# A change to a kernel

A Trainium2 kernel in raw Bass for eight cores. Each change is traced through the code before it is run; then its result is given, and at the end why.

## The inputs

From the reference program:

~~~python
D_MODEL = 1024
BATCH = 8
SEQ = 4096
DEPTH = 1
DEC_BATCH = 32
DEC_SEQ = 64
CHUNK = 64
D_MIX = 2 * D_MODEL
D_A = D_MIX // 2
GMLP_HEADS = 8
GMLP_HEAD_DIM = D_A // GMLP_HEADS
GMLP_CHUNK = 128
D_B = D_MIX - D_A
SSM_HEAD_DIM = 64
SSM_HEADS = D_B // SSM_HEAD_DIM
SSM_GROUPS = 2
SSM_STATE = 128
GN = SSM_GROUPS * SSM_STATE
CONV_W = 4
CONV_DIM = D_B + 2 * GN
SSD_CHUNK = CHUNK
D_IN_PROJ = 3 * D_A + D_B + CONV_DIM + SSM_HEADS
SPLITS = (D_A, 2 * D_A, 3 * D_A, 3 * D_A + D_B, 3 * D_A + D_B + CONV_DIM)
EPS = 1e-5
def setup_inputs(seed: int = 0) -> dict:
    key = jax.random.key(seed)
    ks = jax.random.split(key, 20)
    nrm = jax.random.normal
    dt0 = jnp.exp(jax.random.uniform(ks[12], (DEPTH, SSM_HEADS)) * (np.log(0.1) - np.log(0.001)) + np.log(0.001))
    return {
        "x_prompt": nrm(ks[0], (BATCH, SEQ, D_MODEL), jnp.float32),
        "x_sample": nrm(ks[1], (DEC_BATCH, DEC_SEQ, D_MODEL), jnp.float32),
        "state_ssm": 0.1 * nrm(ks[2], (DEPTH, DEC_BATCH, SSM_HEADS, SSM_HEAD_DIM, SSM_STATE), jnp.float32),
        "state_conv": nrm(ks[3], (DEPTH, DEC_BATCH, CONV_W - 1, CONV_DIM), jnp.float32),
        "norm_in_w": 1.0 + 0.02 * nrm(ks[4], (DEPTH, D_MODEL), jnp.float32),
        "w_in": nrm(ks[5], (DEPTH, D_MODEL, D_IN_PROJ), jnp.float32) * D_MODEL ** -0.5,
        "gmlp_ln_w": 1.0 + 0.02 * nrm(ks[6], (DEPTH, D_A), jnp.float32),
        "gmlp_ln_b": 0.02 * nrm(ks[7], (DEPTH, D_A), jnp.float32),
        "gmlp_ws": nrm(ks[8], (DEPTH, GMLP_HEADS, GMLP_CHUNK, GMLP_CHUNK), jnp.float32) * GMLP_CHUNK ** -0.5,
        "gmlp_bs": 1.0 + 0.02 * nrm(ks[9], (DEPTH, GMLP_HEADS, GMLP_CHUNK), jnp.float32),
        "conv_w": nrm(ks[10], (DEPTH, CONV_W, CONV_DIM), jnp.float32) * CONV_W ** -0.5,
        "conv_b": 0.02 * nrm(ks[11], (DEPTH, CONV_DIM), jnp.float32),
        "dt_bias": dt0 + jnp.log(-jnp.expm1(-dt0)),
        "a_log": jnp.log(jax.random.uniform(ks[13], (DEPTH, SSM_HEADS), minval=1.0, maxval=16.0)),
        "d_skip": 1.0 + 0.02 * nrm(ks[14], (DEPTH, SSM_HEADS), jnp.float32),
        "ssm_norm_w": 1.0 + 0.02 * nrm(ks[15], (DEPTH, D_B), jnp.float32),
        "w_out": nrm(ks[16], (DEPTH, D_MIX, D_MODEL), jnp.float32) * D_MIX ** -0.5,
        "norm_f_w": 1.0 + 0.02 * nrm(ks[17], (D_MODEL,), jnp.float32),
    }
~~~

## The kernel

This version passes the check below. Parts that the changes do not touch are left out, as marked.

~~~python
import contextlib
import numpy as np
import concourse.bass as bass
import concourse.mybir as mybir
from concourse.bass_utils import run_bass_kernel_spmd
F32 = mybir.dt.float32
BF16 = mybir.dt.bfloat16
AF = mybir.ActivationFunctionType
ALU = mybir.AluOpType
AX = mybir.AxisListType
D = 1024
SEQ = 4096
# ... lines 13 to 18 left out
NB = 9
# ... lines 20 to 23 left out
    def __init__(self, nc, es, name, step=1):
        self.h = es.enter_context(nc.semaphore("s_" + name))
        self.step = step
        self.n = 0
    def inc(self, ins):
        ins.then_inc(self.h, self.step)
        self.n += self.step
        return self.n
# ... lines 32 to 35 left out
    def wait_ge(self, sem, v):
        if v > self.seen.get(sem, 0):
            self.eng.wait_ge(sem.h, v)
            self.seen[sem] = v
def v3(ap, inner):
    return ap.rearrange("p (a b) -> p a b", b=inner)
def ntok(m):
    return 512 if m < 8 else 256
def ntil(m):
    return 4 if m < 8 else 2
def build_nc():
    nc = bass.Bass("TRN2", target_bir_lowering=False)
    def din(name, shape):
        return nc.dram_tensor(name, list(shape), F32, kind="ExternalInput").ap()
    def dout(name, shape):
        return nc.dram_tensor(name, list(shape), F32, kind="ExternalOutput").ap()
# ... lines 52 to 55 left out
    nin = din("norm_in_w", (D,))
# ... lines 57 to 59 left out
    gws = din("gmlp_ws", (8, 128, 128))
    gbs = din("gmlp_bs", (8, 128))
    cvw = din("conv_w", (4, CONV))
    cvb = din("conv_b", (CONV,))
    dtb = din("dt_bias", (16,))
    alog = din("a_log", (16,))
    dsk = din("d_skip", (16,))
    snw = din("ssm_norm_w", (D,))
    w_out = din("w_out", (2048, D))
    nfw = din("norm_f_w", (D,))
    yp = dout("yp", (SEQ, D))
    ys = dout("ys", (NS, TS, D)).rearrange("b t d -> (b t) d")
    ossm_p = dout("ossm_p", (1024, 128))
    oconv_p = dout("oconv_p", (3, CONV))
    ossm_s = dout("ossm_s", (NS, 1024, 128))
# ... lines 75 to 80 stand in the diff
    rd = nc.dram_tensor("rd", [NTILES, 2, RDW], BF16).ap()
    wod = nc.dram_tensor("wod", [16, 128, D], BF16).ap()
# ... lines 83 to 87 left out
    with es:
        def sb(name, shape, dt, scope=None):
            return (scope or es).enter_context(nc.sbuf_tensor(name, list(shape), dt))
        def sem(name, step=1):
            return Sem(nc, es, name, step)
        Wz = sb("Wz", (128, 8, D), BF16)
        Wv = sb("Wv", (128, 8, D + 16), BF16)
        xT = [sb("xT%d" % i, (128, 8, 512), BF16) for i in range(2)]
        identF = sb("identF", (128, 128), F32)
        identB = sb("identB", (128, 128), BF16)
        triF = sb("triF", (128, 128), F32)
        triS = sb("triS", (128, 128), F32)
        onesF = sb("onesF", (128, 128), F32)
# ... lines 101 to 103 left out
        cst = sb("cst", (128, 128), F32)
# ... lines 105 to 107 left out
        dtr = sb("dtr", (128, 64), F32)
        sp1 = sb("sp1", (128, 64), F32)
        dtv = sb("dtv", (128, 64), F32)
        dtc = sb("dtc", (128, 64), F32)
        dA = sb("dA", (128, 64), F32)
        lnd = sb("lnd", (128, 64), F32)
        acu = sb("acu", (128, 64), F32)
        tot = sb("tot", (128, 64), F32)
        totq = sb("totq", (128, 64), F32)
        Gt = sb("Gt", (128, 64), F32)
# ... lines 118 to 124 stand in the diff
        dsk_pp = cst[:, 16:24]
        a_bc = cst[:, 24:40]
        dtb_bc = cst[:, 40:56]
        epsc = cst[:, 56:57]
        mh = cst[0:64, 57:58]
        ml = cst[0:64, 58:59]
        t1 = cst[0:64, 59:60]
        cwb = cst[:, 64:124].rearrange("p (b k) -> p b k", k=5)
        def ps(name):
            return es.enter_context(nc.psum_tensor(name, [128, 1024], F32))
        R0, R1, R2, MO = ps("R0"), ps("R1"), ps("R2"), ps("MO")
# ... lines 136 to 141 left out
        hb = [sb("hb%d" % i, (128, D), BF16, esA) for i in range(2)]
        nin_bc = sb("nin_bc", (128, D), F32, esA)
# ... lines 144 to 148 left out
        onesS = sb("onesS", (128, 128), F32, esA)
# ... lines 150 to 160 left out
        esP = contextlib.ExitStack()
# ... lines 162 to 167 stand in the diff
        RmF = sb("RmF", (64, 16), F32, esP)
        tmpm = sb("tmpm", (64, 16), F32, esP)
        WS = [sb("WS%d" % i, (128, 8, 256), F32, esP)[:] for i in range(2)]
        WS += [Wz[:].rearrange("p k n -> p (k n)").bitcast(F32)[:, q * 2048:(q + 1) * 2048].rearrange("p (k n) -> p k n", n=256) for q in range(2)]
        ld_rows = sem("ld_rows", 16)
        ld_mixw = sem("ld_mixw", 16)
        ld_bc = sem("ld_bc", 16)
        pool_pro = sem("pool_pro")
# ... lines 176 to 182 stand in the diff
        wcA_ready = sem("wcA_ready")
        wcP_ready = sem("wcP_ready")
        xTt_full = sem("xTt_full")
        xTt_ready = sem("xTt_ready")
# ... lines 187 to 192 left out
        st_h = [sem("st_h%d" % i, 16) for i in range(2)]
        ld_xT = [sem("ld_xT%d" % i, 16) for i in range(2)]
        st_act = [sem("st_act%d" % i, 16) for i in range(3)]
        st_aT = [sem("st_aT%d" % i, 16) for i in range(4)]
        st_zero = sem("st_zero", 16)
        st_ag = sem("st_ag", 16)
        ld_stg = sem("ld_stg", 16)
        st_stb = sem("st_stb", 16)
        ld_ln = sem("ld_ln", 16)
        st_ov = sem("st_ov", 16)
        st_cv = sem("st_cv", 16)
        act_own = sem("act_own")
        dve_own = sem("dve_own")
# ... lines 206 to 208 left out
        h_ready = sem("h_ready")
        dt_full = sem("dt_full")
        dtr_ready = sem("dtr_ready")
        sp_ready = sem("sp_ready")
        dA_ready = sem("dA_ready")
# ... lines 214 to 219 left out
        ag_ready = sem("ag_ready")
# ... lines 221 to 232 left out
        mx_ready = sem("mx_ready")
        aT_ready = sem("aT_ready")
# ... lines 235 to 251 left out
        pe, act, dve, pool, sp = Eng(nc.tensor), Eng(nc.scalar), Eng(nc.vector), Eng(nc.gpsimd), Eng(nc.sync)
# ... lines 253 to 258 left out
        def act_squares(m, i):
# ... lines 260 to 262 left out
            act.wait_ge(h_ready, max(0, 4 * (m - 2) + i + 1) if m >= 2 else 0)
            sq_done.inc(nc.scalar.activation(out=junk[:], in_=XF[:, i, :], func=AF.Square,
                                             accum_out=ss[:, (m % 2) * 4 + i:(m % 2) * 4 + i + 1]))
        def act_rx(m):
            c, n = (m % 2) * 4, ntil(m)
            act.wait_ge(sq_done, 4 * m + n)
            act.wait_ge(h_ready, max(0, 4 * (m - 1)))
# ... lines 270 to 272 left out
        def dve_h(m, i):
# ... lines 274 to 283 stand in the diff
            for i in range(ntil(m)):
                sp_hrow(m, i)
            sp_hT(m)
        def sp_hrow(m, i):
            t = 4 * m + i
            sp.wait_ge(h_ready, t + 1)
            st_h[t % 2].inc(nc.sync.dma_start(out=hd[t * 128:(t + 1) * 128, :], in_=hb[t % 2][:]))
            if m + 1 < NB and i < ntil(m + 1):
                ld_x[i].inc(nc.sync.dma_start(out=XF[:, i, :], in_=xin(4 * (m + 1) + i)))
# ... lines 293 to 316 stand in the diff
            ld_ws[1].inc(nc.sync.dma_start(out=WS[1], in_=w3[:, :, OG:OG + 256]))
# ... lines 318 to 322 left out
            def step(ins):
                pool.wait_ge(pool_pro, pool_pro.inc(ins))
# ... lines 325 to 369 left out
        def pool_later(m):
            if m == 0:
                pool.wait_ge(wcA_ready, 2)
                pool.wait_ge(wcP_ready, 1)
# ... lines 374 to 417 stand in the diff
                pe.wait_ge(h_ready, i + 1)
                pe.wait_ge(xTt_ready, max(0, i - 1))
                for k in range(8):
# ... lines 421 to 426 stand in the diff
                    ins = nc.tensor.matmul(R1[q:q + 64, h * 128 + q:h * 128 + q + 64], lhsT=Wst[0:64, h, 0:64], rhs=identF[0:64, 0:64],
                                           start=True, stop=True)
            pe_pro.inc(ins)
            pe.wait_ge(dve_pro, DVE_ROWS)
            for b in range(2):
                ins = nc.tensor.matmul(MO[:, b * 512:(b + 1) * 512], lhsT=onesF[:], rhs=WmF[:, 4 * b:4 * b + 4, :], start=True, stop=True)
            pe_pro.inc(ins)
        def dve_setup():
            def step(ins):
# ... lines 436 to 444 stand in the diff
            step(nc.vector.tensor_copy(out=cwb, in_=turned[:, :, 0:5]))
            step(nc.vector.tensor_copy(out=halo_s[:], in_=turned[:, :, 5:17]))
            assert dve_pro.n == DVE_ROWS
            for c in range(2):
                dve.wait_ge(ld_ws[c], 16)
                wcD_ready.inc(nc.vector.tensor_copy(out=Wv[:, :, c * 256:(c + 1) * 256], in_=WS[c]))
# ... lines 451 to 457 stand in the diff
            assert dve_pro.n == DVE_CC
# ... lines 459 to 464 stand in the diff
            dve.wait_ge(act_pro, 3)
            step(nc.vector.tensor_scalar(out=a_bc, in0=a_bc, scalar1=-1.0, scalar2=None, op0=ALU.mult))
            for j in range(8):
                step(nc.vector.tensor_scalar(out=diagD[:, j, :], in0=identF[:], scalar1=dsk_pp[:, j:j + 1], scalar2=None, op0=ALU.mult))
            dve.wait_ge(ld_ws[0], 32)
# ... lines 470 to 477 stand in the diff
                m, n = m - 1, n + 36
            v = 2 * ntil(m)
# ... lines 480 to 485 left out
        def pe_project():
            for m in range(NB):
                n, T = ntil(m), ntok(m)
# ... lines 489 to 500 left out
                if m == 0:
                    pe.wait_ge(xTt_ready, 4)
# ... lines 503 to 506 left out
                    pe.wait_ge(dve_pro, DVE_CC)
                else:
                    pe.wait_ge(ld_xT[m % 2], 16 * ((m + 1) // 2))
                for i in range(n):
                    wait_ring(2 * i)
                    wait_ring(2 * i + 1)
                    if i == 0 and m > 0:
                        pe.wait_ge(mx_ready, 8 * m - 1)
                    va, vb = ring[(2 * i) % 6], ring[(2 * i + 1) % 6]
                    for kk in range(8):
                        lh = X[:, kk, i * 128:(i + 1) * 128]
                        nc.tensor.matmul(va, lhsT=lh, rhs=Wv[:, kk, 0:512], start=(kk == 0), stop=(kk == 7))
                        ins = nc.tensor.matmul(vb, lhsT=lh, rhs=Wv[:, kk, 512:1024], start=(kk == 0), stop=(kk == 7))
                        dins = nc.tensor.matmul(MO[:, i * 16:(i + 1) * 16], lhsT=lh, rhs=Wv[:, kk, 1024:1040],
                                                start=(kk == 0), stop=(kk == 7))
                        if kk == 7:
                            v_full.inc(ins)
                            if i == n - 1:
                                dt_full.inc(dins)
                    if m > 0 and i == 0:
                        pe_actot(m - 1)
                for h in range(8):
# ... lines 529 to 531 left out
                    if m > 0 and h == 0:
                        pe_agT(m - 1)
                    block(k + 2, Wu, h, (ld_wu[h // 2], 16) if h > 1 else (wcP_ready, 1), u_full)
                    pe.wait_ge(xhat_ready, 4 * m + n)
                    if h == 0:
                        pe.wait_ge(dtr_ready, m + 1)
                    elif h == 1:
                        pe.wait_ge(ag_ready, m)
                    pe.wait_ge(mx_ready, max(0, 8 * m + h - 1))
                    W = WmT if m < 8 else WmTs
                    for i in range(n):
                        ins = nc.tensor.matmul(MO[:, (h % 2) * 512 + i * 128:(h % 2) * 512 + (i + 1) * 128],
                                               lhsT=xhat[:, i, h * 128:(h + 1) * 128], rhs=W[:, h, :], start=True, stop=True)
                    mix_full.inc(ins)
                for c in range(8, 12):
                    block(2 * n + 16 + c, Wx, c, (ld_wx[c // 2], 16), x_full)
            for q, (tl, w) in enumerate(((tailp, 3), (tails, 12))):
                for c in range(12):
# ... lines 550 to 553 left out
                    ins = nc.tensor.matmul(ring[kk][0:w, (c % 4) * 128:(c % 4 + 1) * 128], lhsT=tl[:, c, :], rhs=identF[:],
# ... lines 555 to 557 left out
        def pe_actot(m):
            n = 16 * ntil(m)
            pe.wait_ge(dA_ready, m + 1)
            pe.wait_ge(mx_ready, 8 * m + 8)
            nc.tensor.matmul(MO[:, 512:512 + n], lhsT=(triF if m < 8 else triS)[:], rhs=dA[:, 0:n], start=True, stop=True)
            ins = nc.tensor.matmul(MO[:, 576:576 + n], lhsT=(onesF if m < 8 else onesS)[:], rhs=dA[:, 0:n], start=True, stop=True)
            if m == 8:
                for q in range(4):
                    ps0 = 64 * (q % 2)
                    c0 = (q // 2) * 16 + (640 if q % 2 == 0 else 128)
                    ins = nc.tensor.matmul(MO[:, c0:c0 + 16], lhsT=onesF[ps0:ps0 + 64, :],
                                           rhs=dA[ps0:ps0 + 64, (q // 2) * 16:(q // 2 + 1) * 16], start=True, stop=True)
            actot_full.inc(ins)
        def pe_agT(m):
            pe.wait_ge(AG_ready, m + 1)
            for i in range(ntil(m)):
                ins = nc.tensor.matmul(MO[0:64, 512 + i * 128:512 + (i + 1) * 128], lhsT=AG4[:, i, :], rhs=identF[:],
                                       start=True, stop=True)
            agT_full.inc(ins)
        def act_lnd(m):
            n = 16 * ntil(m)
            act.wait_ge(dA_ready, m + 1)
            act.wait_ge(AG_ready, m)
            lnd_ready.inc(nc.scalar.activation(out=lnd[:, 0:n], in_=dtc[:, 0:n], func=AF.Ln))
        def act_dec(m):
            n = ntil(m)
            act.wait_ge(warg_ready, m + 1)
            nc.scalar.activation(out=wdec[:, 4 * m:4 * m + n, :], in_=v3(warg[:, 0:16 * n], 16), func=AF.Exp)
            if m < 8:
                dec_ready.inc(nc.scalar.activation(out=cdp[:, 4 * m:4 * m + 4, :], in_=v3(tot[:], 16), func=AF.Exp))
            else:
                dec_ready.inc(nc.scalar.activation(out=cds[:], in_=v3(totq[:], 16), func=AF.Exp))
# ... lines 590 to 596 stand in the diff
                    act_rx(m + 1)
                if m > 0:
                    act_lnd(m - 1)
                for i in range(n):
                    t = 4 * m + i
                    b = t % 2
                    R = (R0, R1, R2)[i % 3]
# ... lines 604 to 607 left out
                    if m == 8:
                        act.wait_ge(h_ready, 34)
# ... lines 610 to 614 left out
                act.wait_ge(dtr_ready, m + 1)
                act.wait_ge(act_own, act_own.inc(nc.scalar.activation(out=sp1[:, 0:16 * n], in_=sp1[:, 0:16 * n], func=AF.Exp)))
                sp_ready.inc(nc.scalar.activation(out=sp1[:, 0:16 * n], in_=sp1[:, 0:16 * n], func=AF.Ln, bias=1.0))
                def conv_in(c):
                    k = 2 * n + (3 * c if c < 8 else 16 + c)
                    P = ring[k % 6][:, 0:T]
# ... lines 621 to 636 left out
                for h in range(8):
# ... lines 638 to 649 left out
                    if m > 0 and h % 2 == 1 and m + 2 < NB and h // 2 < ntil(m + 2):
# ... lines 651 to 657 left out
        def dve_decay(m):
            n = ntil(m)
            w = 16 * n
            dve.wait_ge(actot_full, m + 1)
            dve.wait_ge(AG_ready, m)
            dve.wait_ge(dec_ready, m)
            nc.vector.tensor_copy(out=acu[:, 0:w], in_=MO[:, 512:512 + w])
            if m == 8:
                q4 = totq[:].rearrange("p (a b h) -> p a b h", b=2, h=16)
                nc.vector.tensor_copy(out=q4[:, :, 0, :], in_=v3(MO[:, 640:672], 16))
                nc.vector.tensor_copy(out=q4[:, :, 1, :], in_=v3(MO[:, 128:160], 16))
            dve.wait_ge(dve_own, dve_own.inc(nc.vector.tensor_copy(out=tot[:, 0:w], in_=MO[:, 576:576 + w])))
            dve.wait_ge(agT_full, m)
            nc.vector.tensor_copy(out=AG4[:, 0:n, 0:32].rearrange("p a (r h) -> p a r h", h=16),
                                  in_=v3(acu[:, 0:w], 16).unsqueeze(2).to_broadcast([128, n, 2, 16]))
            dve.wait_ge(lnd_ready, m + 1)
            dve.wait_ge(dve_own, dve_own.inc(nc.vector.tensor_tensor(out=Gt[:, 0:w], in0=lnd[:, 0:w], in1=acu[:, 0:w], op=ALU.subtract)))
            AG_ready.inc(nc.vector.tensor_copy(out=AG4[:, 0:n, 32:64].rearrange("p a (r h) -> p a r h", h=16),
                                               in_=v3(Gt[:, 0:w], 16).unsqueeze(2).to_broadcast([128, n, 2, 16])))
            warg_ready.inc(nc.vector.tensor_tensor(out=warg[:, 0:w], in0=Gt[:, 0:w], in1=tot[:, 0:w], op=ALU.add))
        def dve_split(m):
# ... lines 679 to 691 stand in the diff
                    t = 4 * m + i
                    b = t % 2
                    R = (R0, R1, R2)[i % 3]
# ... lines 695 to 700 left out
                    dve.wait_ge(dve_own, dve_own.inc(nc.vector.bn_stats(out=bnst[b][:, 6:12], in_=R[:, 512:1024])))
                    bn_ready.inc(nc.vector.bn_aggr(out=mv[b], in_=bnst[b]))
# ... lines 703 to 717 stand in the diff
                        A = acc[:, c % 3, 0:T]
                    else:
                        A = v3(acc[:, c % 3, 0:T], 64)
                    for k in range(3):
                        src = raw[:, c, k:k + T] if m < 8 else raws[:, c, :, k:k + 64]
                        ins = nc.vector.scalar_tensor_tensor(out=A, in0=src, scalar=cwb[:, c, k:k + 1], in1=A, op0=ALU.mult, op1=ALU.add)
                        if k < 2:
                            dve.wait_ge(dve_own, dve_own.inc(ins))
                    conv_done.inc(ins)
                for h in range(8):
# ... lines 728 to 733 left out
                    if h == 1:
                        dve.wait_ge(sp_ready, m + 1)
                        dve.wait_ge(lnd_ready, m)
                        dve.wait_ge(dve_own, dve_own.inc(nc.vector.scalar_tensor_tensor(out=dtv[:, 0:w], in0=dtr[:, 0:w], scalar=0.0,
# ... lines 738 to 740 left out
                        dA_ready.inc(nc.vector.tensor_tensor(out=v3(dA[:, 0:w], 16), in0=v3(dtv[:, 0:w], 16),
                                                             in1=a_bc.unsqueeze(1).to_broadcast([128, n, 16]), op=ALU.mult))
                    if h == 3 and m < 8:
                        dve.wait_ge(ld_stg, 16 * (m + 1))
                        dve.wait_ge(st_stb, 16 * m)
                        stb_ready.inc(nc.vector.tensor_scalar(out=stb[:], in0=stg[:], scalar1=snw_pp[:, m:m + 1], scalar2=None, op0=ALU.mult))
                    dve.wait_ge(u_full, 8 * m + h + 1)
                    dve.wait_ge(sg_ready, 8 * m + h + 1)
                    dve.wait_ge(aT_ready, max(0, 8 * m + h - 1))
                    ug_ready.inc(nc.vector.tensor_tensor(out=ug[h % 2][:, 0:T], in0=ring[(k + 2) % 6][:, 0:T], in1=sg[h % 2][:, 0:T], op=ALU.mult))
                    dve.wait_ge(mix_full, 8 * m + h + 1)
                    Pm = MO[:, (h % 2) * 512:(h % 2) * 512 + T]
                    if m < 8:
                        o3, p3, c3 = v3(mx[:, h % 2, 0:T], 128), v3(Pm, 128), Cc[:, h, :].unsqueeze(1).to_broadcast([128, 4, 128])
                    else:
                        o3, p3, c3 = v3(mx[:, h % 2, 0:T], 64), v3(Pm, 64), Cc[:, h, 0:64].unsqueeze(1).to_broadcast([128, 4, 64])
                    mx_ready.inc(nc.vector.scalar_tensor_tensor(out=o3, in0=p3, scalar=lnw_pp[:, h:h + 1], in1=c3, op0=ALU.mult, op1=ALU.add))
# ... lines 758 to 766 left out
        def pool_project():
# ... lines 768 to 774 stand in the diff
                if m > 0:
# ... lines 776 to 780 left out
                if m == 8:
                    for i in range(2):
                        pool.wait_ge(ovx_ready, i + 1)
                        pool.wait_ge(ld_ln, 32)
                        pool.wait_ge(pool_own, pool_own.inc(nc.gpsimd.tensor_tensor(out=XF[:, i, :], in0=XF[:, i, :], in1=XF[:, 2, :], op=ALU.mult)))
                        ov_ready.inc(nc.gpsimd.tensor_tensor(out=XF[:, i, :], in0=XF[:, i, :], in1=XF[:, 3, :], op=ALU.add))
                for h in range(8):
# ... lines 788 to 790 left out
                    pool.wait_ge(mx_ready, q + 1)
                    pool.wait_ge(ug_ready, q + 1)
                    pool.wait_ge(st_aT[h % 4], 16 * (2 * m + h // 4))
                    aT_ready.inc(nc.gpsimd.tensor_tensor(out=aTr[h % 4][:, 0:T], in0=mx[:, h % 2, 0:T], in1=ug[h % 2][:, 0:T], op=ALU.mult))
        def sp_ag(m):
            n, T = ntil(m), ntok(m)
            sp.wait_ge(ag_ready, m + 1)
            sp.wait_ge(st_zero, 16 * (m + 1))
            st_ag.inc(nc.sync.dma_start(out=agd[:, 512 * m:512 * m + T], in_=Vag[:, 0:T]))
            for s in range(2):
# ... lines 801 to 815 stand in the diff
                sp.wait_ge(v_full, 34)
            elif f > 1:
                sp.wait_ge(D_full, 4 * (2 * f - 2))
                sp.wait_ge(E_full, 2 * (2 * f - 2))
            sp.wait_ge(st_ag, ST_AG * (m + 1))
            tk = slice(512 * m + c0, 512 * m + c0 + 256)
            ld_dec[s].inc(nc.sync.dma_start(out=LG[s][32:64, :], in_=agd[32:64, tk]))
            ld_dec[s].inc(nc.sync.dma_start(out=VA[s], in_=agd[0:32, tk]))
        def sp_half(f):
            m, c0, s = f // 2, 256 * (f % 2), f % 2
            if f == 0:
                sp.wait_ge(v_full, 34)
                for q in range(3):
                    sp.wait_ge(st_act[q], 64)
            elif f > 1:
                sp.wait_ge(yo_full, 2 * (2 * f - 2))
            ld_xbc[s].inc(nc.sync.dma_start(out=xbc[s], in_=actd[m, :, :, c0:c0 + 256].rearrange("c p t -> p c t")))
            if f > 1:
                sp.wait_ge(st_full, 2 * (2 * f - 2))
            ld_xtok[s].inc(nc.sync.dma_start_transpose(out=xtok[s], in_=actd[m, 0:10, :, c0:c0 + 256].rearrange("c p t -> (c p) t")))
        def sp_rfl(t):
            if t == 0:
                sp.wait_ge(v_full, 34)
            else:
                sp.wait_ge(D_full, max(0, 4 * (t - 1)))
            sp.wait_ge(st_ag, ST_AG * (t // 4 + 1))
            for s in range(2):
                ld_rfl[t % 2].inc(nc.sync.dma_start(out=Rfl[t % 2][16 * s:16 * s + 16, :],
                                                    in_=rd[t, s, 0:32768].rearrange("(r c) -> r c", c=2048)))
        def sp_project():
            sp.wait_ge(pool_pro, POOL_PRO)
            for m in range(NB):
                n, T = ntil(m), ntok(m)
# ... lines 849 to 855 stand in the diff
                    ld_stg.inc(nc.sync.dma_start(out=stg[:], in_=w_out[1024 + m * 128:1152 + m * 128, :]))
                    if m > 0:
                        sp_h(m + 1)
                st_zero.inc(nc.sync.dma_start(out=rd[4 * m:4 * m + n].rearrange("t s (r c) -> (t s r c)", c=2176).rearrange("(p a f) -> p a f", p=128, f=544),
                                              in_=zer[:].unsqueeze(1).to_broadcast([128, n, 544])))
                if m == 8:
                    ld_ln.inc(nc.sync.dma_start(out=XF[:, 2, :], in_=lnw.partition_broadcast(128)))
                    ld_ln.inc(nc.sync.dma_start(out=XF[:, 3, :], in_=lnb.partition_broadcast(128)))
                if m > 0:
                    sp_ag(m - 1)
                if m == 8:
# ... lines 867 to 882 stand in the diff
                            sp_hT(1)
                    if h == 4 and m < 8:
                        sp.wait_ge(stb_ready, m + 1)
# ... lines 886 to 893 stand in the diff
            st_cv.inc(nc.sync.dma_start(out=oconv_s, in_=XF[0:12, 2:4, :].rearrange("p a b -> p (a b)")[:, 0:CONV]))
# ... lines 895 to 899 left out
        esP.close()
        xhat = sb("xhat", (128, 4, D), BF16, esA)
# ... lines 902 to 980 left out
        fin_full = sem("fin_full")
# ... lines 982 to 988 stand in the diff
            for s in st_aT:
# ... lines 990 to 997 left out
        def pe_scan():
            P = [R0[:, 0:512], R0[:, 512:1024]]
            Q = [R1[:, 0:512], R1[:, 512:1024]]
            O = [MO[:, 0:512], MO[:, 512:1024]]
            read_P = [(cvo_ready, 1), (cvo_ready, 1)]
            read_Q = [(cvo_ready, 2), (cvo_ready, 2)]
            read_Y = [(cvo_ready, 2), (cvo_ready, 2)]
            read_O = [(mx_ready, 72), (ag_ready, 9)]
            def z_block(m, zb):
                T, b, X = ntok(m), zb % 2, xT[(m + 1) % 2]
                pe.wait_ge(ld_wz, 128)
                pe.wait_ge(ld_xT[(m + 1) % 2], 16 * (m // 2 + 5))
                pe.wait_ge(*read_P[b])
                for k in range(8):
                    ins = nc.tensor.matmul(P[b][:, 0:T], lhsT=Wz[:, k, zb * 128:(zb + 1) * 128], rhs=X[:, k, 0:T], start=(k == 0), stop=(k == 7))
# ... lines 1013 to 1087 left out
            def out_a(t, c):
# ... lines 1089 to 1091 left out
                pe.wait_ge(*read_O[c])
# ... lines 1093 to 1097 left out
            def out_b(t, c):
                pe.wait_ge(*read_O[c])
# ... lines 1100 to 1164 left out
        def act_scan():
            def silu_z(m, zb):
                T = ntok(m)
# ... lines 1168 to 1243 left out
        def dve_scan():
# ... lines 1245 to 1281 left out
            def diag(t):
# ... lines 1283 to 1285 left out
                dve.wait_ge(dve_own, dve_own.inc(nc.vector.tensor_tensor(out=dgj[:], in0=R1[:, 512:640], in1=identF[:], op=ALU.mult)))
# ... lines 1287 to 1359 left out
            def step(ins):
                pool.wait_ge(pool_own, pool_own.inc(ins))
# ... lines 1362 to 1471 left out
~~~

## The check

Each version is built for the chip and then run in the instruction-level simulator with its race detector on. The run must end, and the outputs must be finite and agree with the reference within bounds. A version can fail by a data race, a semaphore race, a deadlock, NaN or inf, wrong values, a read of memory that it has not written, or a refusal by the build. The simulator fills memory that was never written with NaN and refuses most reads of bytes that still belong to an earlier tile. The race detector takes semaphore waits and drains, with what follows from them, as order. Queue order serves between TensorE's matmuls and transposes, except in the row-tile case below; on another engine it does not order a compute instruction's write after an earlier compute instruction's read, whatever the distance. It also counts as data races, when nothing orders them, two engines on one PSUM bank and 32-partition quadrant, reads included; two matmuls from different row tiles of one tiling mode into one bank and quadrant; and two Pool instructions in which different Q7 cores both read or both write the same 16 partitions, the cores being counted from each operand's start partition. A wait on an engine's compute instruction covers its earlier compute instructions. Most reads of SBUF or PSUM bytes last written under another tensor's name are refused, padding included.

## Change 1, to the kernel above

~~~diff
--- before.py
+++ after.py
@@ -75,6 +75,7 @@
     oconv_s = dout("oconv_s", (NS, 3, CONV)).rearrange("b k c -> (b k) c")
     ov_s = dout("ov_s", (NS, TS, D)).rearrange("b t d -> (b t) d")
     hd = nc.dram_tensor("hd", [NTOK, D], BF16).ap()
+    xTd = nc.dram_tensor("xTd", [NB, 128, 8, 512], BF16).ap()
     atd = nc.dram_tensor("atd", [NB, 128, 8, 512], BF16).ap()
     actd = nc.dram_tensor("actd", [NB, 12, 128, 512], BF16).ap()
     agd = nc.dram_tensor("agd", [64, NTOK], BF16).ap()
@@ -118,7 +119,6 @@
         warg = sb("warg", (128, 64), F32)
         AG4 = sb("AG4", (128, 4, 64), F32)
         Vhi = sb("Vhi", (64, 512), BF16)
-        Vlo = sb("Vlo", (64, 512), F32)
         Vag = sb("Vag", (64, 512), BF16)
         lnw_pp = cst[:, 0:8]
         snw_pp = cst[:, 8:16]
@@ -162,6 +162,7 @@
         Wst = sb("Wst", (128, 8, 128), F32, esP)
         WmF = sb("WmF", (128, 8, 128), F32, esP)
         bsB = sb("bsB", (128, D), F32, esP)
+        row1 = sb("row1", (1, 2 * D), F32, esP)
         rows = sb("rows", (24, 128), F32, esP)
         cvcs = sb("cvcs", (17, CONV), F32, esP)
         dskB = sb("dskB", (128, 16), F32, esP)
@@ -176,7 +177,9 @@
         act_pro = sem("act_pro")
         dve_pro = sem("dve_pro")
         pe_pro = sem("pe_pro")
-        ld_nin = sem("ld_nin", 16)
+        ld_row1 = sem("ld_row1", 16)
+        ld_bias = sem("ld_bias", 16)
+        st_xT = [sem("st_xT%d" % i, 16) for i in range(2)]
         ld_ws = [sem("ld_ws%d" % i, 16) for i in range(4)]
         ld_dtw = sem("ld_dtw", 16)
         wcD_ready = sem("wcD_ready")
@@ -274,10 +277,12 @@
             t = 4 * m + i
             c = (m % 2) * 4 + i
             dve.wait_ge(rx_ready, m + 1)
-            dve.wait_ge(ld_nin, 16)
             if m == 0 and i >= 2:
                 dve.wait_ge(xTt_full, i - 1)
-            dve.wait_ge(st_h[t % 2], 16 * (t // 2))
+            if m == 1:
+                dve.wait_ge(xTt_full, 4)
+            if m > 0:
+                dve.wait_ge(st_h[t % 2], 16 * ((t - 4) // 2))
             h_ready.inc(nc.vector.scalar_tensor_tensor(out=hb[t % 2][:], in0=XF[:, i, :], scalar=rx[:, c:c + 1], in1=nin_bc[:],
                                                        op0=ALU.mult, op1=ALU.mult))
         def sp_h(m):
@@ -293,24 +298,21 @@
         def sp_hT(m):
             n = ntil(m)
             for b in range(2):
-                sp.wait_ge(st_h[b], 16 * (4 * m + n) // 2)
+                sp.wait_ge(st_h[b], 16 * (4 * (m - 1) + n) // 2)
             if m >= 2:
                 sp.wait_ge(x_full, 12 * (m - 1))
                 sp.wait_ge(u_full, 8 * (m - 1))
+                sp.wait_ge(st_xT[m % 2], 16 * (m // 2))
             T = ntok(m)
             ld_xT[m % 2].inc(nc.sync.dma_start_transpose(out=xT[m % 2][:, :, 0:T], in_=hd[512 * m:512 * m + T, :]))
         w3 = w_in.rearrange("(k p) n -> p k n", p=128)
         def sp_setup():
             for i in range(4):
                 ld_x[i].inc(nc.sync.dma_start(out=XF[:, i, :], in_=xin(i)))
-            ld_nin.inc(nc.sync.dma_start(out=nin_bc[:], in_=nin.partition_broadcast(128)))
             for c in range(4):
                 ld_ws[c].inc(nc.sync.dma_start(out=WS[c], in_=w3[:, :, OV + c * 256:OV + (c + 1) * 256]))
-            for out, in_ in ((bsB, gbs.rearrange("h t -> (h t)")), (dskB, dsk), (cst[:, 24:40], alog), (cst[:, 40:56], dtb)):
-                ld_bc.inc(nc.sync.dma_start(out=out[:, :], in_=in_.partition_broadcast(128)))
-            for i in range(4):
-                sp.wait_ge(h_ready, i + 1)
-                st_h[i % 2].inc(nc.sync.dma_start(out=hd[i * 128:(i + 1) * 128, :], in_=hb[i % 2][:]))
+                if c == 1:
+                    ld_mixw.inc(nc.sync.dma_start(out=Wst[:], in_=gws.rearrange("h t s -> t h s")))
             sp.wait_ge(wcD_ready, 1)
             ld_ws[0].inc(nc.sync.dma_start(out=WS[0], in_=w3[:, :, OX:OX + 256]))
             sp.wait_ge(wcD_ready, 2)
@@ -374,44 +376,47 @@
             ld_wz.inc(nc.gpsimd.dma_start(out=Wz[:, m, :], in_=w3[:, m, OZ:OZ + 1024]))
             st_woa.inc(nc.gpsimd.dma_start(out=wod[m], in_=w_out[m * 128:(m + 1) * 128, :]))
         def act_setup():
+            ld_row1.inc(nc.scalar.dma_start(out=row1[:, 0:1024], in_=nin.rearrange("(o n) -> o n", o=1)))
             for k, w in enumerate((lnw, snw, lnb)):
                 ld_rows.inc(nc.scalar.dma_start(out=rows[8 * k:8 * k + 8, :], in_=w.rearrange("(k p) -> k p", p=128)))
             ld_rows.inc(nc.scalar.dma_start(out=cvcs[0:4, :], in_=cvw[:, :]))
             ld_rows.inc(nc.scalar.dma_start(out=cvcs[4:5, :], in_=cvb.rearrange("(o n) -> o n", o=1)))
             ld_rows.inc(nc.scalar.dma_start(out=cvcs[5:17, :], in_=sconv))
-            ld_mixw.inc(nc.scalar.dma_start(out=Wst[:], in_=gws.rearrange("h t s -> t h s")))
             for i in range(4):
                 act_squares(0, i)
             act.wait_ge(pool_pro, POOL_ID)
             act_rx(0)
+            ld_bias.inc(nc.scalar.dma_start(out=row1[:, 1024:2048], in_=gbs.rearrange("(o h) t -> o (h t)", o=1)))
+            for out, in_ in ((dskB, dsk), (cst[:, 24:40], alog), (cst[:, 40:56], dtb)):
+                ld_bc.inc(nc.scalar.dma_start(out=out[:, :], in_=in_.partition_broadcast(128)))
             for i in range(4):
                 act.wait_ge(xTt_full, i + 1)
                 xTt_ready.inc(nc.scalar.copy(out=xT[0][:, :, i * 128:(i + 1) * 128], in_=v3((R2, R0)[i % 2][:], 128)))
-            act.wait_ge(pe_pro, 2)
+            act.wait_ge(pe_pro, 3)
             nc.scalar.copy(out=WmF[0:64, :, :], in_=v3(R1[0:64, :], 128))
             act_pro.inc(nc.scalar.copy(out=WmF[64:128, :, 64:128], in_=v3(R1[64:128, :], 128)[:, :, 64:128]))
             act.wait_ge(ld_ws[2], 16)
             wcA_ready.inc(nc.scalar.copy(out=Wv[:, :, 512:768], in_=WS[2]))
-            act.wait_ge(pe_pro, 3)
+            act.wait_ge(pe_pro, 5)
             nc.scalar.copy(out=WmTs[0:64, :, 0:64], in_=v3(R1[0:64, :], 128)[:, :, 0:64])
             act_pro.inc(nc.scalar.copy(out=WmTs[64:128, :, 64:128], in_=v3(R1[64:128, :], 128)[:, :, 64:128]))
             act.wait_ge(ld_ws[3], 16)
             wcA_ready.inc(nc.scalar.copy(out=Wv[:, :, 768:1024], in_=WS[3]))
-            act.wait_ge(ld_bc, 64)
+            act.wait_ge(ld_bc, 48)
             act_pro.inc(nc.scalar.activation(out=a_bc, in_=a_bc, func=AF.Exp))
             act.wait_ge(ld_ws[1], 32)
             wcA_ready.inc(nc.scalar.copy(out=Wg[:, :, 0:256], in_=WS[1]))
         def pe_setup():
             pe.wait_ge(pool_pro, POOL_ID)
+            pe.wait_ge(ld_row1, 16)
+            for b in range(2):
+                ins = nc.tensor.matmul(R1[:, b * 512:(b + 1) * 512], lhsT=onesF[0:1, :], rhs=row1[:, b * 512:(b + 1) * 512], start=True, stop=True)
+            pe_pro.inc(ins)
             pe.wait_ge(ld_rows, 96)
             nc.tensor.matmul(MO[:, 0:24], lhsT=rows[:], rhs=identF[0:24, 0:24], start=True, stop=True)
             for c in range(12):
                 ins = nc.tensor.matmul(MO[:, 64 + c * 17:81 + c * 17], lhsT=cvcs[:, c * 128:(c + 1) * 128], rhs=identF[0:17, 0:17],
                                        start=True, stop=True)
-            pe_pro.inc(ins)
-            pe.wait_ge(ld_mixw, 16)
-            for h in range(8):
-                ins = nc.tensor.matmul(R1[:, h * 128:(h + 1) * 128], lhsT=Wst[:, h, :], rhs=identF[:], start=True, stop=True)
             pe_pro.inc(ins)
             pe.wait_ge(dve_pro, 1)
             for i in range(4):
@@ -421,6 +426,17 @@
                     ins = nc.tensor.matmul((R2, R0)[i % 2][:, k * 128:(k + 1) * 128], lhsT=hb[i % 2][:, k * 128:(k + 1) * 128],
                                            rhs=identB[:], start=True, stop=True)
                 xTt_full.inc(ins)
+            pe.wait_ge(dve_pro, 2)
+            pe.wait_ge(ld_mixw, 16)
+            for h in range(8):
+                ins = nc.tensor.matmul(R1[:, h * 128:(h + 1) * 128], lhsT=Wst[:, h, :], rhs=identF[:], start=True, stop=True)
+            pe_pro.inc(ins)
+            pe.wait_ge(ld_bias, 16)
+            pe.wait_ge(xTt_ready, 3)
+            for b in range(2):
+                ins = nc.tensor.matmul(R2[:, b * 512:(b + 1) * 512], lhsT=onesF[0:1, :], rhs=row1[:, 1024 + b * 512:1024 + (b + 1) * 512],
+                                       start=True, stop=True)
+            pe_pro.inc(ins)
             pe.wait_ge(act_pro, 1)
             for h in range(8):
                 for q in (0, 64):
@@ -436,9 +452,11 @@
                 dve.wait_ge(dve_pro, dve_pro.inc(ins))
             dve.wait_ge(pool_pro, POOL_ID)
             step(nc.vector.tensor_copy(out=identB[:], in_=identF[:]))
+            dve.wait_ge(pe_pro, 1)
+            step(nc.vector.tensor_copy(out=nin_bc[:], in_=R1[:]))
             for i in range(4):
                 dve_h(0, i)
-            dve.wait_ge(pe_pro, 1)
+            dve.wait_ge(pe_pro, 2)
             turned = v3(MO[:, 64:268], 17)
             step(nc.vector.tensor_copy(out=cst[:, 0:16], in_=MO[:, 0:16]))
             step(nc.vector.tensor_copy(out=lnb_pp, in_=MO[:, 16:24]))
@@ -451,7 +469,8 @@
             dve.wait_ge(act_pro, 1)
             step(nc.vector.tensor_copy(out=WmT[:], in_=WmF[:]))
             dve.wait_ge(pe_pro, 4)
-            dve.wait_ge(ld_bc, 64)
+            step(nc.vector.tensor_copy(out=bsB[:], in_=R2[:]))
+            dve.wait_ge(pe_pro, 6)
             for h in range(8):
                 step(nc.vector.scalar_tensor_tensor(out=Cc[:, h, :], in0=MO[:, h * 128:(h + 1) * 128], scalar=lnb_pp[:, h:h + 1],
                                                     in1=bsB[:, h * 128:(h + 1) * 128], op0=ALU.mult, op1=ALU.add))
@@ -459,6 +478,7 @@
             dve.wait_ge(pool_pro, POOL_PRO)
             step(nc.vector.tensor_copy(out=RmB[:], in_=RmF[:]))
             step(nc.vector.tensor_copy(out=v3(sel[:], 64), in_=RmF[0:32, :].unsqueeze(2).to_broadcast([32, 16, 64])))
+            dve.wait_ge(ld_bc, 48)
             dsk3 = dskB[:].rearrange("p (j t) -> p t j", t=2)
             step(nc.vector.tensor_copy(out=cst[0:64, 16:24], in_=dsk3[0:64, 0, :]))
             step(nc.vector.tensor_copy(out=cst[64:128, 16:24], in_=dsk3[64:128, 1, :]))
@@ -470,8 +490,8 @@
             wcD_ready.inc(nc.vector.tensor_copy(out=Wx[:, :, 0:256], in_=WS[0]))
         POOL_ID = 6
         POOL_PRO = POOL_ID + 3 + 2 + 3 + 1 + 12 + 2 + 3 + 1 + 2 + 1
-        DVE_ROWS = 1 + 4
-        DVE_CC = DVE_ROWS + 1 + 8
+        DVE_ROWS = 1 + 1 + 4
+        DVE_CC = DVE_ROWS + 1 + 1 + 8
         DVE_PRO = DVE_CC + 2 + 2 + 1 + 8
         def freed(m, n):
             if n < 0:
@@ -590,7 +610,7 @@
         def act_project():
             act.wait_ge(dve_pro, DVE_PRO)
             act.wait_ge(wcD_ready, 3)
-            act.wait_ge(pe_pro, 4)
+            act.wait_ge(pe_pro, 6)
             for m in range(NB):
                 n, T = ntil(m), ntok(m)
                 if 1 <= m < NB - 1:
@@ -679,13 +699,20 @@
             T = ntok(m)
             P = MO[0:64, 512:512 + T]
             dve.wait_ge(agT_full, m + 1)
-            dve.wait_ge(dve_own, dve_own.inc(nc.vector.tensor_copy(out=Vhi[:, 0:T], in_=P)))
-            dve.wait_ge(dve_own, dve_own.inc(nc.vector.tensor_tensor(out=Vlo[:, 0:T], in0=P, in1=Vhi[:, 0:T], op=ALU.subtract)))
-            dve.wait_ge(dve_own, dve_own.inc(nc.vector.tensor_scalar(out=Vlo[:, 0:T], in0=Vlo[:, 0:T], scalar1=ml, scalar2=None, op0=ALU.mult)))
+            dve.wait_ge(dve_own, dve_own.inc(nc.vector.tensor_scalar(out=Vhi[:, 0:T], in0=P, scalar1=ml, scalar2=None, op0=ALU.mult)))
             dve.wait_ge(st_ag, ST_AG * m)
-            ag_ready.inc(nc.vector.scalar_tensor_tensor(out=Vag[:, 0:T], in0=Vhi[:, 0:T], scalar=mh, in1=Vlo[:, 0:T], op0=ALU.mult, op1=ALU.add))
+            ag_ready.inc(nc.vector.tensor_tensor(out=Vag[:, 0:T], in0=P, in1=Vhi[:, 0:T], op=ALU.subtract))
+        def dve_dt(m):
+            n = ntil(m)
+            w = 16 * n
+            dve.wait_ge(dt_full, m + 1)
+            dve.wait_ge(dA_ready, m)
+            dve.wait_ge(dve_own, dve_own.inc(nc.vector.tensor_tensor(out=v3(dtr[:, 0:w], 16), in0=v3(MO[:, 0:w], 16),
+                                                                    in1=dtb_bc.unsqueeze(1).to_broadcast([128, n, 16]), op=ALU.add)))
+            dtr_ready.inc(nc.vector.scalar_tensor_tensor(out=sp1[:, 0:w], in0=dtr[:, 0:w], scalar=-1.0, in1=dtr[:, 0:w],
+                                                         op0=ALU.mult, op1=ALU.min))
         def dve_project():
-            dve.wait_ge(pe_pro, 4)
+            dve.wait_ge(pe_pro, 6)
             for m in range(NB):
                 n, T = ntil(m), ntok(m)
                 for i in range(n):
@@ -703,15 +730,11 @@
                     dve.wait_ge(rv_ready, t + 1)
                     dve.wait_ge(bn_ready, t + 1)
                     nb_ready.inc(nc.vector.scalar_tensor_tensor(out=nb[b], in0=mv[b][:, 0:1], scalar=-1.0, in1=rv[b], op0=ALU.mult, op1=ALU.mult))
+                    if i == n - 1:
+                        dve_dt(m)
                     if m > 0 and m + 1 < NB and i < ntil(m + 1):
                         dve_h(m + 1, i)
                 w = 16 * n
-                dve.wait_ge(dt_full, m + 1)
-                dve.wait_ge(dA_ready, m)
-                dve.wait_ge(dve_own, dve_own.inc(nc.vector.tensor_tensor(out=v3(dtr[:, 0:w], 16), in0=v3(MO[:, 0:w], 16),
-                                                                        in1=dtb_bc.unsqueeze(1).to_broadcast([128, n, 16]), op=ALU.add)))
-                dtr_ready.inc(nc.vector.scalar_tensor_tensor(out=sp1[:, 0:w], in0=dtr[:, 0:w], scalar=-1.0, in1=dtr[:, 0:w],
-                                                             op0=ALU.mult, op1=ALU.min))
                 def conv(c):
                     dve.wait_ge(xraw_ready, 12 * m + c + 1)
                     if m < 8:
@@ -768,7 +791,7 @@
             pool.wait_ge(dve_pro, DVE_PRO)
             pool.wait_ge(wcD_ready, 3)
             pool.wait_ge(wcA_ready, 3)
-            pool.wait_ge(pe_pro, 4)
+            pool.wait_ge(pe_pro, 6)
             carry_done.inc(nc.gpsimd.memset(raw[:, :, 0:3], 0.0))
             for m in range(NB):
                 n, T = ntil(m), ntok(m)
@@ -801,15 +824,24 @@
                 dst = rd[4 * m:4 * m + n, s, :].rearrange("t (r c) -> r t c", c=2176)[:, :, 0:128]
                 st_ag.inc(nc.sync.dma_start(out=dst, in_=v3(Vag[16 * s:16 * s + 16, 0:T], 128)))
         ST_AG = 48
+        def sp_xTst(m):
+            T = ntok(m)
+            if m == 0:
+                sp.wait_ge(xTt_ready, 4)
+            else:
+                sp.wait_ge(ld_xT[m % 2], 16 * ((m + 1) // 2))
+            st_xT[m % 2].inc(nc.sync.dma_start(out=xTd[m, :, :, 0:T], in_=xT[m % 2][:, :, 0:T]))
         def sp_xT(m):
             T = ntok(m)
+            sp.wait_ge(st_xT[m % 2], 16 * (m // 2 + 1))
+            sp.wait_ge(st_xT[(m + 1) % 2], 16 * (5 if m % 2 else 4))
             if m == 0:
                 sp.wait_ge(x_full, 96)
                 sp.wait_ge(u_full, 64)
             else:
                 sp.wait_ge(x_full, 108)
                 sp.wait_ge(z_full, max(0, 8 * (m - 1)))
-            ld_xT[(m + 1) % 2].inc(nc.sync.dma_start_transpose(out=xT[(m + 1) % 2][:, :, 0:T], in_=hd[512 * m:512 * m + T, :]))
+            ld_xT[(m + 1) % 2].inc(nc.sync.dma_start(out=xT[(m + 1) % 2][:, :, 0:T], in_=xTd[m, :, :, 0:T]))
         def sp_dec(f):
             m, c0, s = f // 2, 256 * (f % 2), f % 2
             if f == 0:
@@ -849,7 +881,7 @@
                 if m < 8:
                     sp.wait_ge(stb_ready, m)
                     if m == 0:
-                        sp.wait_ge(pe_pro, 4)
+                        sp.wait_ge(pe_pro, 6)
                         sp.wait_ge(dve_pro, DVE_PRO)
                         sp.wait_ge(wcD_ready, 3)
                         sp.wait_ge(wcA_ready, 3)
@@ -867,16 +899,14 @@
                     for i in range(2):
                         sp.wait_ge(ov_ready, i + 1)
                         st_ov.inc(nc.sync.dma_start(out=ov_s[i * 128:(i + 1) * 128, :], in_=XF[:, i, :]))
-                    sp_xT(0)
-                    sp_dec(0)
-                    sp_half(0)
-                    sp_rfl(0)
                 def st_c(c):
                     sp.wait_ge(act_ready, 12 * m + c + 1)
                     st_act[c % 3].inc(nc.sync.dma_start(out=actd[m, c, :, 0:T], in_=actb[c % 3][:, 0:T]))
                 for h in range(8):
                     if h > 0:
                         st_c(h - 1)
+                    if h == 2:
+                        sp_xTst(m)
                     if m == 0 and 3 <= h < 7:
                         sp_hrow(1, h - 3)
                         if h == 6:
@@ -886,8 +916,13 @@
                         st_stb.inc(nc.sync.dma_start(out=wod[8 + m], in_=stb[:]))
                     sp.wait_ge(aT_ready, 8 * m + h + 1)
                     st_aT[h % 4].inc(nc.sync.dma_start(out=atd[m, :, h, 0:T], in_=aTr[h % 4][:, 0:T]))
+                    if m == 8 and h == 6:
+                        sp_xT(0)
                 for c in range(7, 12):
                     st_c(c)
+            sp_dec(0)
+            sp_half(0)
+            sp_rfl(0)
             sp.wait_ge(cvo_ready, 1)
             st_cv.inc(nc.sync.dma_start(out=oconv_p, in_=acc[0:3, :, :].rearrange("p a b -> p (a b)")))
             sp.wait_ge(cvo_ready, 2)
@@ -982,7 +1017,7 @@
         ss_ready = sem("ss_ready")
         def first_phase_over(e):
             for s, v in ((x_full, 108), (mix_full, 72), (tailT_full, 2), (actot_full, 9), (act_ready, 108), (mx_ready, 72), (cvo_ready, 2),
-                         (aT_ready, 72), (st_h[0], 16 * 17), (st_h[1], 16 * 17), (st_zero, 144), (st_stb, 128), (st_cv, 32), (st_ov, 32)):
+                         (aT_ready, 72), (st_h[0], 16 * 15), (st_h[1], 16 * 15), (st_zero, 144), (st_stb, 128), (st_cv, 32), (st_ov, 32)):
                 e.wait_ge(s, v)
             for s in st_act:
                 e.wait_ge(s, 16 * 36)
~~~

### Trace

1. Hunks in order.
- `xTd` DRAM tensor added; `Vlo` dropped.
- `row1` (1×2048 F32) added in `esP`.
- `ld_nin` replaced by `ld_row1`, `ld_bias` and `st_xT[2]`.
- `dve_h`: new guards on `hb`.
- `sp_hT`: `st_h` counts shifted by one macro tile, plus a wait on `st_xT`.
- `sp_setup`: loses the `nin_bc` and constant loads and the four `hd` stores; gains `Wst`.
- `act_setup`: gains the row and constant loads. `pe_pro` renumbered.
- `pe_setup`: broadcasts `nin` into R1 and the bias into R2 with K=1; the `Wst` turn moves after the xTt loop.
- `dve_setup`: copies `nin_bc` and `bsB` from PSUM; `DVE_ROWS` 6, `DVE_CC` 16.
- `dve_split`: two operations. `dve_dt` moved into the tile loop.
- SP: `sp_xTst` stores xT, `sp_xT` reloads it from `xTd`, first scan loads move to the end. Final `st_h` becomes 16*15.

2. `pe_pro` count. nin gives 1, rows and cvcs 2, `Wst` 3, bias 4, the 64-blocks 5, the ones sum 6. ACT waits 3 before reading R1 into `WmF` and 5 before `WmTs`. DVE waits 1 for nin, 2 for MO, 4 for bias, 6 for the sums. The four project or SP waits become 6. All agree.

3. `dve_pro` count. `identB` 1, `nin_bc` 2, then cst, `lnb_pp`, `cwb` and `halo_s` make 6 = `DVE_ROWS`. `WmT` 7, `bsB` 8, eight `Cc` 16 = `DVE_CC`. Both asserts hold.

4. Does the setup lock up? PE needs `ld_row1` (first on ACT), `ld_rows`, `dve_pro` 1, then `h_ready`. DVE reaches `dve_h(0,0)` after `pe_pro` 1 and `rx_ready`; `dve_h(0,2)` needs `xTt_full` 1, which PE gives after `h_ready` 1. ACT issues `ld_bias` before its xTt copies. PE's bias needs `xTt_ready` 3, earlier on ACT than `pe_pro` 3. `act_pro` 1 needs only `pe_pro` 3. There is no cycle.

5. PSUM in setup.
- R1: nin written, read by DVE (`dve_pro` 2), and PE waits `pe.wait_ge(dve_pro, 2)` before `Wst`; ACT reads after 3, PE rewrites after `act_pro` 1.
- R2: xTt i=0 and i=2; `xTt_ready` 3 means ACT has read i=2, then the bias goes in, and DVE reads it after 4. While DVE reads R2, PE writes R1 and MO.
- The project ring may reuse R2 only after `pe.wait_ge(dve_pro, DVE_CC)`, past `bsB`.
- The K=1 matmuls start at row 0. A semaphore chain separates them from the K=128 ones in the same banks. The PSUM page's rule of bank × quadrant is met.

6. Operands. `onesF[0:1, :]` against `row1[:, b*512...]` gives M=128, N=512, one bank, F32 output: legal. Who writes `onesF` by `POOL_ID`? The Pool lines are left out. In the earlier version PE read `onesF` after `DVE_ROWS`, and the printed chain there reaches Pool only through `POOL_ID`; the new read has that same wait directly. `row1` halves are disjoint: one guarded by `ld_row1` 16, one by `ld_bias` 16. `gbs` flattened as (h t) matches `bsB[:, h*128...]`.

7. Constants. `ld_bc` now has three DMAs, 48. ACT waits 48 before `a_bc`, DVE waits 48 before `dskB`. `bsB` is no longer a DMA target.

8. `hb` reuse. m=0: i=2 waits `xTt_full` 1, i=3 waits 2. m=1: waits 4, covering PE's last reads. Stores now begin at t=4: t=6 waits st_h[0] 16 (t=4 stored), t=8 waits 32 (4 and 6), t=33 waits 16*14 on st_h[1] (5 to 31 odd is 14). `sp_hT(1)` wants 16*4//2=32, two per buffer; `sp_hT(8)` wants 16*30//2=240, fifteen. The final 16*15 matches tiles 4 to 33.

9. Removed SP waits on `h_ready`. Does the XF reload for m=1 lose its order? Its line is among those left out. SP still waits `wcD_ready` 1, an increment after all four `dve_h(0,i)` on DVE, and a wait covers earlier instructions of that engine; `h_ready` follows `rx_ready`, so ACT's squares are covered too. The removed stores left `hd[0:512]` unwritten; its sole printed later reader was `sp_xT(0)`, now on `xTd`.

10. `sp_xTst`. m=0 waits `xTt_ready` 4. m=1 waits ld_xT[1] 16, m=2 ld_xT[0] 16, m=8 ld_xT[0] 16*4 (loads 2,4,6,8). Overwrite: `sp_hT(2)` wants st_xT[0] 16, stored at m=0, h=2 and issued earlier on SP; `sp_hT(8)` wants 64: stores 0,2,4,6. Correct and not circular.

11. `sp_xT`. m=0 writes xT[1]: st_xT[0]≥16 and st_xT[1]≥64 (1,3,5,7); `x_full` 96 and `u_full` 64 finish PE's reads of tile 7. m=1 writes xT[0]: st_xT[0]≥80, including tile 8's store, and st_xT[1]≥16. m=8: st_xT[0]≥80. The SBUF layout in and out is the same, T=256 for tile 8. PE's `16 * (m // 2 + 5)` matches four project loads plus the new one. The DMA page says queue order does not order a read after a write; the `st_xT` waits supply it.

12. Could the moved scan loads block SP? `sp_dec(0)`, `sp_half(0)` and `sp_rfl(0)` wait only on `v_full` 34, `st_ag` 48 and st_act 64, all reached by then. `cvo_ready` comes from compute; no printed project wait needs these loads.

13. `dve_split`. On low rows ml=1: Vhi=bf16(P), Vag=P−Vhi. On high rows ml=0: Vhi=0, Vag=bf16(P). The old sum gave the same, provided the masks are complementary 0/1; their Pool lines are left out. Each operation takes one PSUM input. Vhi rewritten at m+1: `agT_full` comes from PE after its earlier `pe.wait_ge(ag_ready, m)`, so the old read is ordered. Vag keeps `st_ag`.

14. `dve_dt` at i=n−1: `dins` follows the `v_full` matmul by one instruction, so no new stall cycle. `dA_ready` m covers old `dtr` readers; ACT's use of sp1 ended before DVE's `sp_ready` wait. PE's next bank-0 write at h=0 waits `dtr_ready` m+1; `pe_agT` writes bank 1.

15. Space: `row1` adds 8 KiB per partition in a short scope, `Vlo` frees 2; the total cannot be formed. Overlays of `row1` start after `pe_pro` 6.

16. No fault found. The riskiest new access is the scan reload into `xT`, closed by `sp.wait_ge(st_xT[(m + 1) % 2], 16 * (5 if m % 2 else 4))` with the `x_full` wait. What remains is the unseen masks, space and Pool lines. A pass is forecast.

Verdict before the run: it passes the check (chance of passing: 83 in 100).

### Result

The version passed the check.

## Why change 1 passed

A near version failed with a semaphore race:

~~~text
SemaphoreRace: Activation (I-156) increments semaphore 107:s_ld_row1 from 16 to 32 and is not ordered after PE (I-263)'s wait for it >= 16, which can be met by Activation (I-133) (incremented it to 16) and also by this update: on hardware the wait may pass after either.
~~~

From that version to this one (the hunks that bear on the fault; 9 others are left out):

~~~diff
--- before.py
+++ after.py
@@ -179,4 +179,5 @@
         pe_pro = sem("pe_pro")
         ld_row1 = sem("ld_row1", 16)
+        ld_bias = sem("ld_bias", 16)
         st_xT = [sem("st_xT%d" % i, 16) for i in range(2)]
         ld_ws = [sem("ld_ws%d" % i, 16) for i in range(4)]
@@ -386,5 +387,5 @@
             act.wait_ge(pool_pro, POOL_ID)
             act_rx(0)
-            ld_row1.inc(nc.scalar.dma_start(out=row1[:, 1024:2048], in_=gbs.rearrange("(o h) t -> o (h t)", o=1)))
+            ld_bias.inc(nc.scalar.dma_start(out=row1[:, 1024:2048], in_=gbs.rearrange("(o h) t -> o (h t)", o=1)))
             for out, in_ in ((dskB, dsk), (cst[:, 24:40], alog), (cst[:, 40:56], dtb)):
                 ld_bc.inc(nc.scalar.dma_start(out=out[:, :], in_=in_.partition_broadcast(128)))
@@ -431,5 +432,5 @@
                 ins = nc.tensor.matmul(R1[:, h * 128:(h + 1) * 128], lhsT=Wst[:, h, :], rhs=identF[:], start=True, stop=True)
             pe_pro.inc(ins)
-            pe.wait_ge(ld_row1, 32)
+            pe.wait_ge(ld_bias, 16)
             pe.wait_ge(xTt_ready, 3)
             for b in range(2):
~~~

The easiest place to break was the staging row `row1`. Two DMAs from the Activation queue fill it: `nin` into columns 0 to 1023, then `gbs` into columns 1024 to 2047. PE consumes the halves at different times.

This version counts the second on its own semaphore, `ld_bias.inc(...)`, and PE waits `pe.wait_ge(ld_bias, 16)` before the bias matmuls. So `ld_row1` is incremented once, and `pe.wait_ge(ld_row1, 16)` has one meaning.

The near version put both on `ld_row1`, with waits for 16 and 32. Its message says Activation I-156 takes the semaphore from 16 to 32 unordered after PE I-263's wait for 16, which I-133 can meet and the update can meet too. I-133 is likely the `nin` load, I-156 the `gbs` load. Between them the printed ACT lines wait only on its own squares and on `pool_pro`, never on PE or on `ld_row1`, and the message reports that nothing orders the second load after PE's wait.

The rule behind the message is that an increment must be ordered after a wait it could also meet, or after the increments which that wait counted. The DMA page gives the chip reason: each DMA's engines post increments separately, so two in flight on one semaphore can reach 16 before the first has landed. Harm on a chip was not run.

`ld_rows`, waited at its full 96, has no partial wait to confuse.

The trace in hindsight. Step 6 decided it: "one guarded by `ld_row1` 16, one by `ld_bias` 16". It gave the separate semaphores as a fact but did not say why one shared semaphore would race, and step 16 named the `xT` reload as riskiest instead. Recounted, that reload is sound too: `st_xT[0]` gets five stores (80), `st_xT[1]` four (64).

Step 6 (who writes `onesF`), step 9 (the XF reload for m=1), step 13 (`mh` and `ml`) and step 15 (space and overlays) rested on left-out lines. The pass settles those doubts for the checker: no uninitialised read, no race, values within bounds, and the build found space. It settles nothing about a chip.

To carry over. When a change loads two parts of a buffer by separate DMAs and consumes them at separate times, check that no wait for the first count shares a semaphore with a later DMA that nothing orders after that wait or after the completion of the DMAs it counts.
